# A change to a kernel

A Trainium2 kernel in raw Bass. Each change is traced through the code before it is run; then its result is given, and at the end why.

## The inputs

From the reference program:

~~~python
D_MODEL = 1024
BATCH = 1
SEQ = 256
DEPTH = 1
CHUNK = 64
D_MIX = D_MODEL
N_GROUPS = 4
GROUP_W = D_MIX // N_GROUPS
HEAD_DIM = 64
FOX_HEADS = GROUP_W // HEAD_DIM
FOX_DH = HEAD_DIM
Q_BLOCK = 128
FOX_BIAS_INIT = 2.0
GDN_HEADS = GROUP_W // HEAD_DIM
GDN_DK = HEAD_DIM
GDN_DV = HEAD_DIM
GDN_CONV = 4
HG_HEADS = GROUP_W // HEAD_DIM
HG_DK = HEAD_DIM
HG_DV = HEAD_DIM
HG_KW = HG_HEADS * HG_DK
GLA_HEADS = GROUP_W // HEAD_DIM
GLA_DV = HEAD_DIM
GLA_DK = HEAD_DIM // 2
GLA_KW = GLA_HEADS * GLA_DK
GLA_RANK = 16
GLA_NORM = 16.0
LA_BLOCK = 16
D_FF = ((8 * D_MODEL // 3 + 255) // 256) * 256
FFN_CONV = 3
EPS = 1e-6
IN_SIZES = (
    3 * GROUP_W, FOX_HEADS,
    3 * GROUP_W, GDN_HEADS, GDN_HEADS, GROUP_W,
    HG_KW, HG_KW, GROUP_W, GROUP_W,
    2 * GLA_KW, GROUP_W, GLA_RANK, GROUP_W,
)
IN_COLS = sum(IN_SIZES)
DEPTH_2 = 2
N_A_LAYERS = DEPTH_2 // 2
N_B_LAYERS = DEPTH_2 - N_A_LAYERS
CONV_WIDTH = 3
N_HEADS = 8
HEAD_DIM_2 = D_MODEL // (2 * N_HEADS)
def setup_inputs(seed=0):
    out = dict(first_inputs(seed))
    for name, value in second_inputs(seed + 1).items():
        if name != "x":
            out[name + "_2"] = value
    return out
def setup_inputs(seed=0):
    import zlib
    import numpy as np
    out = dict(_drawn_inputs(seed))
    spreads = {}
    factors = {'fox_b_f': 67.952, 'gla_b_gk': 3.324, 'ffn_conv_b': 2.87, 'g_pre_ple_2': 4.64}
    for name, (base, spread) in spreads.items():
        noise = np.random.default_rng([zlib.crc32(name.encode()), seed]).standard_normal(out[name].shape)
        drawn = base * np.exp(spread * noise) if base else spread * noise
        out[name] = jnp.asarray(drawn.astype(out[name].dtype))
    for name, factor in factors.items():
        out[name] = (out[name] * factor).astype(out[name].dtype)
    return out
~~~

## The kernel

This version passes the check below. Parts that the changes do not touch are left out, as marked.

~~~python
import math
from contextlib import ExitStack
import numpy as np
import concourse.bass as bass
from concourse import mybir
F = mybir.dt.float32
R = mybir.dt.float32r
I32 = mybir.dt.int32
ALU = mybir.AluOpType
ACT = mybir.ActivationFunctionType
AX = mybir.AxisListType.X
P = 128
TOK = 256
TT = TOK // P
D = 1024
KC = D // P
BLK = 2048
RING = 3
# ... lines 19 to 43 left out
SMALL = 28
# ... lines 45 to 49 left out
PC, N_PC = {}, 0
# ... lines 51 to 61 left out
PREP = ("norm1", "norm2", "pre_mix0", "pre_ffn0", "pre_ple0", "kv", "pre_ffn1", "pre_ple1")
# ... lines 63 to 65 left out
T_PARTS = 5
# ... lines 67 to 93 left out
def build(nc, weights, small_in, x_in, masks_in, ident_in, channel_in, row_in, w_gk_in, p_in, table_in,
# ... lines 95 to 98 left out
    with ExitStack() as ctx:
        sems = {}
        def sem(name):
            if name not in sems:
                sems[name] = ctx.enter_context(nc.semaphore(name))
            return sems[name]
        def sb(name, shape, dt=F):
            return ctx.enter_context(nc.sbuf_tensor(name, shape, dt))
        raw = sb("raw", [P, RING, BLK])
        w_hi = sb("w_hi", [P, RING, BLK], R)
        w_lo = sb("w_lo", [P, RING, BLK], R)
# ... lines 110 to 115 left out
        h_hi, h_lo = h_both[:, :, 0, :], h_both[:, :, 1, :]
        last_hi, last_lo = h_last[:, :, 0, :], h_last[:, :, 1, :]
        channel = sb("channel", [P, N_PC])
# ... lines 119 to 209 left out
        PS = ctx.enter_context(nc.psum_tensor("PS", [P, 8, 512], F))
# ... lines 211 to 256 left out
        sum_1 = sq[:, 0:512]
        r_1 = xn[:, 0, 768:1024]
        r_1_col = xn[:, 1, 768:772]
# ... lines 260 to 272 left out
        def ch(name, j=0):
            return channel[:, PC[name] + j:PC[name] + j + 1]
# ... lines 275 to 300 left out
        QUARTERS = [slice(HALF * q, HALF * (q + 1)) for q in range(4)]
# ... lines 302 to 313 left out
        raw_loaded = [sem(f"raw_loaded{s}") for s in range(RING)]
        hi_ready, lo_ready, block_used = sem("hi_ready"), sem("lo_ready"), sem("block_used")
        bank_summed, x_chunk = sem("bank_summed"), sem("x_chunk")
        hi_chunk, lo_chunk = sem("hi_chunk"), sem("lo_chunk")
# ... lines 318 to 327 left out
        gain_row = v_tok[:, 0, :]
        by_quarter = prod.rearrange("p c n -> p (c n)").rearrange("p (b n) -> p b n", b=4)
        sum_of_squares, norm_bias, norm_r = (att_stat[0][:, a:b] for a, b in ((0, 4), (4, 6), (6, 8)))
        def hi_at(p, c):
            return KC * p + c + 1
        def chunk_at(p, c):
            return KC * (p + (p > 5)) + c + 1
# ... lines 335 to 351 stand in the diff
                sp.wait_ge(lo_ready, n - RING + 1)
                sp.dma_start(raw[:, n % RING, :], weights[n - 1]).then_inc(raw_loaded[n % RING], 16)
            def weights_in_pieces(n):
                sp.wait_ge(lo_ready, n - RING + 1)
                for piece in range(3):
                    rows = slice(32 * piece, 32 * piece + 32)
                    sp.dma_start(raw[rows, n % RING, :], weights[n - 1][rows]).then_inc(sem("piece_loaded"), 16)
                    pieces[0] += 1
                    sp.wait_ge(sem("piece_loaded"), 16 * pieces[0])
                sp.dma_start(raw[96:P, n % RING, :], weights[n - 1][96:P]).then_inc(raw_loaded[n % RING], 16)
            pieces = [0]
            sp.dma_start(w_gk, w_gk_in).then_inc(sem("ident_and_channel"), 16)
            weights_in(3)
            sp.dma_start(row[:, :], row_in.partition_broadcast(P)).then_inc(sem("mix_inputs"), 16)
            sp.dma_start(masks, masks_in).then_inc(sem("mix_inputs"), 16)
# ... lines 367 to 373 left out
            with sp.Fori(5, 1 + whole) as i:
                for s in range(RING):
                    sp.wait_ge(lo_ready, RING * i + (s - RING + 1))
                    sp.dma_start(raw[:, s, :], weights[bass.ds(RING * i + (s - 1), 1)].rearrange("a p n -> (a p) n")) \
                        .then_inc(raw_loaded[s], 16)
            for n in range(RING + whole * RING, N_BLOCKS):
                weights_in(n)
            for b in range(4):
                t, half = divmod(b, 2)
                sp.wait_ge(x_chunk, 7 * KC + b + 1)
                sp.dma_start(out[t * P:(t + 1) * P, half * 512:(half + 1) * 512], by_quarter[:, b, :]).then_inc(sem("stored"), 16)
            sp.wait_ge(sem("stored"), 16 * 4)
        @block.gpsimd
        def _(pool):
# ... lines 388 to 394 left out
            pool.memset(zeros_r[:, :].bitcast(F), 0.0).then_inc(once("zeros")[0], 1)
# ... lines 396 to 413 left out
        def _(pe):
            def mm(o, lhs, rhs, start=True, stop=True):
                return pe.matmul(o, lhs, rhs, start=start, stop=stop)
            def block_ready(n):
                pe.wait_ge(hi_ready, n + 1)
                pe.wait_ge(lo_ready, n + 1)
            def columns(n0, slot, bank, operand, channel_major=True, middle=(), chunks=None):
                block_ready(n0)
                a_hi, a_lo = operand
                for f in range(2):
# ... lines 424 to 426 left out
                    for k in range(KC):
                        if chunks is not None and f == 0:
                            pe.wait_ge(lo_chunk, chunks + k)
# ... lines 430 to 444 left out
                last.then_inc(block_used, 1)
            def wide_columns(n0, slot, bank):
# ... lines 447 to 453 left out
                last.then_inc(block_used, 1)
            def add(o, lhs, rhs, start=False, stop=False):
                return pe.matmul(o, lhs, rhs, start=start, stop=stop, skip_group_check=True)
            def columns_by_chunk(p, n0, banks, operand):
                a_hi, a_lo = operand
                high, low = [(k, 0) for k in range(KC)], [(k, 1) for k in range(KC)]
# ... lines 460 to 462 left out
                for k, lo in order:
                    pe.wait_ge(lo_chunk if lo else hi_chunk, chunk_at(p, k) if lo else hi_at(p, k))
                    for j, bank in enumerate(banks):
# ... lines 466 to 469 left out
                        elif second:
                            pe.wait_ge(hi_ready, n0 + 2)
                        elif k == 1 and j == 0 and not lo:
                            pe.wait_ge(lo_ready, n0 + 2)
                            for f in range(2):
                                add(PS[:, banks[1], f * TOK:(f + 1) * TOK], w_lo[:, (n0 + 1) % RING, f * P:f * P + P], a_hi[:, 0, :])
                        for f in range(2):
                            at = k * 256 + f * P
                            o = PS[:, bank, f * TOK:(f + 1) * TOK]
                            if lo:
                                last = add(o, w_hi[:, slot, at:at + P], a_lo[:, k, :], False, k == KC - 1)
                                if k == KC - 1 and f == 1:
                                    last.then_inc(block_used, 1)
# ... lines 483 to 486 left out
            def columns_by_part(n0, bank, low_last, middle, chunks=None):
                slot = n0 % RING
                def part(w, lo, first=False, last=False):
                    for f in range(2):
                        o = PS[:, bank, f * TOK:(f + 1) * TOK]
                        for k in range(KC):
                            if chunks is not None and f == 0 and lo:
                                pe.wait_ge(lo_chunk, chunks + k)
# ... lines 495 to 500 left out
                pe.wait_ge(hi_ready, n0 + 1)
                part(w_hi, False, first=True)
                if low_last:
                    pe.wait_ge(lo_ready, n0 + 1)
                    part(w_lo, False)
                    middle()
                    part(w_hi, True, last=True).then_inc(block_used, 1)
                else:
                    part(w_hi, True)
                    middle()
                    pe.wait_ge(lo_ready, n0 + 1)
                    part(w_lo, False, last=True).then_inc(block_used, 1)
            def channel_rows(n0, slot, operand, k0, first, final, bank_of=lambda c: c // 2, signal=True, at_chunk=None,
# ... lines 514 to 528 left out
                last.then_inc(block_used, 1)
# ... lines 530 to 576 left out
            def last_layer(p, q):
                def token_major(slot, operand, k0, b, bank, first, final, high=True, low=True):
                    t, half = divmod(b, 2)
                    tok = slice(t * P, (t + 1) * P)
                    o = PS[:, bank, :]
                    for kk in range(2):
                        at = slice(kk * D + half * 512, kk * D + (half + 1) * 512)
                        hi, lo = (a[:, k0 + kk, tok] for a in operand)
# ... lines 585 to 598 left out
                last.then_inc(block_used, 1)
                n = STEP["ple_gate1"]
                gate = lambda j, b: token_major((n + j) % RING, operand_of(p + 1), 2 * j, b, b, j == 0, j == 3)
                for j in range(2):
                    pe.wait_ge(hi_chunk, hi_at(p + 1, 2 * j + 1))
                    pe.wait_ge(lo_chunk, chunk_at(p + 1, 2 * j + 1))
# ... lines 605 to 609 left out
                    last.then_inc(block_used, 1)
# ... lines 611 to 616 left out
                def turn_x(b):
                    t, half = divmod(b, 2)
# ... lines 619 to 621 left out
                for k in (2 * 2 + 1, KC - 1):
                    pe.wait_ge(hi_chunk, hi_at(p + 1, k))
                    pe.wait_ge(lo_chunk, chunk_at(p + 1, k))
                pe.wait_ge(hi_ready, n + 3)
                for b in range(2):
                    token_major((n + 2) % RING, operand_of(p + 1), 4, b, b, False, False, low=False)
                pe.wait_ge(lo_ready, n + 3)
                for b in range(2):
                    token_major((n + 2) % RING, operand_of(p + 1), 4, b, b, False, False, high=False)
                block_ready(n + 3)
# ... lines 632 to 658 left out
            def first_columns():
                def small_products(k):
                    if k == 0:
                        block_ready(0)
                    at = slice(k * SMALL, (k + 1) * SMALL)
                    o = PS[0:SMALL, 7, 0:TOK]
                    add(o, w_hi[:, 0, at], h_hi[:, k, :], k == 0)
                    add(o, w_lo[:, 0, at], h_hi[:, k, :])
                    last = add(o, w_hi[:, 0, at], h_lo[:, k, :], False, k == KC - 1)
# ... lines 668 to 691 stand in the diff
                pe.wait_ge(sem("proj_bank_read0"), 1)
                for t in range(TT):
                    last = pe.transpose(PS[:, 1, t * SMALL:(t + 1) * SMALL], small_t[:, t * P:(t + 1) * P],
                                        ident[0:SMALL, 0:SMALL])
                last.then_inc(sem("small_turned"), 1)
            def gk_product():
                for t in range(TT):
                    last = mm(PS[:, 2, t * P:(t + 1) * P], gk_t[:, t * P:(t + 1) * P], w_gk)
# ... lines 700 to 702 left out
            def project(n, f, ks=range(KC)):
                slot, bank = n % RING, bank_of_block(n)
                low_last = n == 2 or 4 <= n <= 7
                if f == 0 and ks[0] == 0:
                    if low_last:
                        pe.wait_ge(hi_ready, n + 1)
                    else:
                        block_ready(n)
                    if n > 4:
                        pe.wait_ge(sem(f"proj_bank_read{n % 2}"), {5: 1, 6: 2}.get(n, n // 2))
                tok = slice(f * P, (f + 1) * P)
                if low_last:
                    last = project_by_part(n, f, slot, bank)
                for k in () if low_last else ks:
                    if MIX_ORDER[n] in CHANNEL_MAJOR:
                        at = k * 256 + f * P
                        ws_hi, ws_lo = w_hi[:, slot, at:at + P], w_lo[:, slot, at:at + P]
                        o = PS[:, bank, f * TOK:(f + 1) * TOK]
                        add(o, ws_hi, h_hi[:, k, :], k == 0, False)
                        add(o, ws_hi, h_lo[:, k, :], False, False)
                        last = add(o, ws_lo, h_hi[:, k, :], False, k == KC - 1)
                    else:
                        at = slice(k * 256, (k + 1) * 256)
                        o = PS[:, bank, f * 256:(f + 1) * 256]
                        add(o, h_hi[:, k, tok], w_hi[:, slot, at], k == 0, False)
                        add(o, h_hi[:, k, tok], w_lo[:, slot, at], False, False)
                        last = add(o, h_lo[:, k, tok], w_hi[:, slot, at], False, k == KC - 1)
                if f == 1 and ks[-1] == KC - 1:
                    last.then_inc(block_used, 1)
            def project_by_part(n, f, slot, bank):
# ... lines 733 to 742 left out
                if f == 0:
                    pe.wait_ge(lo_ready, n + 1)
# ... lines 745 to 747 left out
            def quarter(n, q):
# ... lines 749 to 833 left out
            def gdn_state_in(c):
                t, half = divmod(c, 2)
# ... lines 836 to 847 left out
            def gdn_state_out(c):
                t, half = divmod(c, 2)
# ... lines 850 to 911 left out
            def la_exponents(k, part):
# ... lines 913 to 927 left out
                last.then_inc(sem("hg_exps" if part == 0 else "gla_exps"), 1)
# ... lines 929 to 955 left out
            def la_all():
# ... lines 957 to 961 left out
                quarter(BLOCK_OF["hg_g"], 0)
                la_exponents(1, 0)
                for lv in range(8):
# ... lines 965 to 967 left out
                    if lv < 3:
                        quarter(BLOCK_OF["hg_g"], lv + 1)
                    for q in {3: (0,), 4: (1,), 5: (2,), 6: (3,)}.get(lv, ()):
                        quarter(BLOCK_OF["gla_g"], q)
# ... lines 972 to 982 left out
                projected(pe, "hg_g")
                projected(pe, "gla_g")
                turn_mixed((0, 1))
                pe.wait_ge(sem("pairs_read"), 9)
                for h in range(8):
                    last = add(o(h, 1), a_top[:, la_top_unit(h), :], src(h, 0), False, True)
                last.then_inc(sem("la_out"), 1)
# ... lines 990 to 997 stand in the diff
            project(3, 0)
            project(3, 1)
            gates()
            project(4, 0)
            project(4, 1)
            project(5, 0)
            gdn_tokens((0, 1), 1)
            project(5, 1)
            gdn_tokens((2,), 2)
            project(6, 0)
            project(6, 1)
            gdn_channels()
            project(7, 0)
            gdn_grams()
            project(7, 1)
            project(8, 0)
            fills = [(8, 2), (8, 3), (9, 0), (9, 1), (9, 2), (9, 3), (10, 0), (10, 1), (10, 2), (10, 3)]
            for lv in range(5):
                gdn_cx(lv)
                quarter(*fills[2 * lv])
                gdn_xcx(lv)
                quarter(*fills[2 * lv + 1])
            gdn_solve()
            fox_turn()
            quarter(11, 0)
# ... lines 1023 to 1025 left out
            quarter(11, 1)
# ... lines 1027 to 1029 left out
            quarter(11, 2)
# ... lines 1031 to 1115 left out
            def ffn_and_ple(layer, p, q):
# ... lines 1117 to 1131 left out
                for j in range(4):
                    n = STEP[f"ple_gate{layer}"] + j
                    pe.wait_ge(hi_chunk, hi_at(p + 1, 2 * j + 1))
                    pe.wait_ge(lo_chunk, chunk_at(p + 1, 2 * j + 1))
# ... lines 1136 to 1225 left out
        def _(act):
# ... lines 1227 to 1233 left out
            def split(n, slot, lap, steady=True):
                act.wait_ge(raw_loaded[slot], 16 * lap)
                if steady:
                    act.wait_ge(block_used, n - (RING - 1))
                act.activation(w_hi[:, slot, :], raw[:, slot, :], ACT.Copy).then_inc(hi_ready, 1)
            def ahead(n):
                if n + 2 < N_BLOCKS:
                    split(n + 2, (n + 2) % RING, (n + 2) // RING + 1, n + 2 >= RING)
            def prepare(p, splits_between=()):
                hi = operand_of(p)[0]
                for b in range(4):
                    for c in (2 * b, 2 * b + 1):
                        if p:
                            act.wait_ge(x_chunk, KC * (p - 1) + c + 1)
                        act.activation(hi[:, c, :], x[:, c, :], ACT.Identity, scale=ch(PREP[p], c)).then_inc(hi_chunk, 1)
# ... lines 1249 to 1251 left out
            def prepare_led(p, query=lambda c: None):
                hi, row = operand_of(p)[0], KC * (p - 1)
                def high(c, updates):
                    act.wait_ge(x_chunk, row + updates)
                    act.activation(hi[:, c, :], x[:, c, :], ACT.Identity, scale=ch(PREP[p], c)).then_inc(hi_chunk, 1)
# ... lines 1257 to 1259 left out
                high(2, 1)
                high(3, 2)
                square(1, 2)
                high(4, 4)
# ... lines 1264 to 1266 left out
                high(5, 6)
                square(2, 6)
                query(2)
                query(3)
                high(6, 7)
                query(4)
                high(7, 8)
                square(3, 8)
                query(5)
# ... lines 1276 to 1298 stand in the diff
                at = 0
                for part in parts:
                    n = part.shape[1]
                    mark(act.activation(part, PS[:, bank, at:at + n], ACT.Ln, scale=1.0 / D, bias=eps[:, :]))
                    at += n
                act.wait_ge(own, count[0])
                if squared is not None:
                    mark(act.activation(squared, dst, ACT.Exp, scale=-1.0))
                    act.wait_ge(own, count[0])
                for part in parts:
                    ins = act.activation(part, part, ACT.Exp, scale=-0.5)
                ins.then_inc(sem("x_rstd"), 1)
            def squares_of_y(u, q, n_used):
# ... lines 1312 to 1316 left out
                act.wait_ge(block_used, n_used)
                act.activation(sq4[:, 3, TOK:512], PS[:, 3, TOK:512], ACT.Square).then_inc(sem("y_squares"), 1)
            def first_operand(p, q):
                act.activation(first_x, x[:, 0, :], ACT.Identity, scale=ch(PREP[p]))
                act.activation(second_x, x[:, 1, :], ACT.Identity, scale=ch(PREP[p], 1))
                act.activation(first_gain, ch("post", KC * q), ACT.Identity, scale=ch(PREP[p]))
                act.activation(second_gain, ch("post", KC * q + 1), ACT.Identity, scale=ch(PREP[p], 1))
            def rstd_y(q):
                act.wait_ge(sem("y_ms"), q + 1)
                link(act.activation(r_y, PS[:, 7, 0:TOK], ACT.Ln, scale=1.0 / D, bias=eps[:, :]))
                act.activation(r_y, r_y, ACT.Exp, scale=-0.5).then_inc(sem("y_rstd"), 1)
            def mixed_hi(banks):
                for b in banks:
# ... lines 1330 to 1342 stand in the diff
                    ins = act.activation(tokm[:, t, TOKM[MIX_ORDER[n]], :], PS[:, 4 + n % 2, t * GROUP:(t + 1) * GROUP],
                                         ACT.Copy, scale=r_1_col[:, 2 * t:2 * t + 1])
                ins.then_inc(sem(f"proj_bank_read{n % 2}"), 1)
            def gdn_last_tap(s, n):
                if s == 0:
                    act.wait_ge(sem("ident_and_channel"), 48)
                act.wait_ge(sem("gdn_scaled"), s + 1)
                for f in range(2):
                    ins = act.activation(chm[:, 2 * s + f, :], PS[:, bank_of_block(n), f * TOK:(f + 1) * TOK], ACT.Identity,
                                         scale=ch("gdn_conv", 3 * 6 + 2 * s + f))
                ins.then_inc(sem("gdn_last_tap"), 1)
            def gates():
                act.wait_ge(sem("mix_inputs"), 32)
                act.wait_ge(sem("small_turned"), 1)
                act.activation(small.rearrange("p t n -> p (t n)"), PS[:, 1, 0:TT * SMALL], ACT.Copy) \
                    .then_inc(once("small_ready")[0], 1)
                act.activation(level_masks[:, :, :], masks[:, 0:N_LEVEL_MASKS, :], ACT.Copy) \
# ... lines 1360 to 1366 left out
            def gate_exps():
# ... lines 1368 to 1370 left out
                for hh in range(2):
                    a = slice(64 * hh, 64 * hh + 64)
# ... lines 1373 to 1399 left out
            def rstd16(ready, done, scale, n=16):
# ... lines 1401 to 1403 left out
                act.activation(s, s, ACT.Exp, scale=-0.5).then_inc(once(done)[0], 1)
            def gdn_channels():
                act.wait_ge(sem("gdn_channel_major"), 1)
                act.activation(chm[:, 0:6, :].rearrange("p f n -> p (f n)"),
                               PS[:, 0:3, :].rearrange("p b n -> p (b n)"), ACT.Copy).then_inc(once("gdn_copied")[0], 1)
# ... lines 1409 to 1414 left out
            def gdn_cx(lv):
                act.wait_ge(sem("cx"), lv + 1)
                act.activation(flat(y_gd), PS[:, 2, 0:8 * HALF], ACT.Copy).then_inc(sem("cx_copied"), 1)
# ... lines 1418 to 1449 left out
            def fox_turn():
                act.wait_ge(sem("fox_turned"), 1)
                act.activation(flat(fq_t), PS[:, 6, :], ACT.Copy, scale=ch("fox_qn"))
                act.activation(flat(fk_t), PS[:, 7, :], ACT.Copy, scale=ch("fox_kn")).then_inc(once("fox_copied")[0], 1)
            def la_parts():
                act.wait_ge(sem("la_ready"), 1)
                act.activation(la_hi, la.rearrange("p t f n -> p t (f n)"), ACT.Copy).then_inc(sem("la_hi"), 1)
# ... lines 1457 to 1464 left out
            def fox_copy(r):
                act.wait_ge(sem("fox_probs_turned"), r + 1)
                act.activation(probs_t[:, 2 * r:2 * r + 2, :, :].rearrange("p h j n -> p h (j n)"), PS[:, 6:8, 0:3 * P],
                               ACT.Copy).then_inc(sem("fox_probs_copied"), 1)
# ... lines 1469 to 1472 left out
            def la_turn_keys():
                act.wait_ge(sem("hg_keys_turned"), 1)
                act.activation(flat(chm[:, 9:11, :]), PS[:, 2, :], ACT.Copy).then_inc(sem("la_keys"), 1)
            def la_exps(k, part):
                tfn = lambda v: v.rearrange("p (f t n) -> p t f n", t=TT, n=P)
                slot = 2 * (k % 2)
                if part == 0:
# ... lines 1480 to 1486 left out
                else:
                    act.wait_ge(sem("gla_exps"), k + 1)
                    src = PS[:, 6, :].rearrange("p (t l n) -> p l t n", l=2, n=P)
                    act.activation(w_lv[:, slot:slot + 2, 512:768].rearrange("p l (t n) -> p l t n", n=P), src, ACT.Exp) \
                        .then_inc(sem("level_exp"), 1)
            def la_diagonals():
                act.wait_ge(sem("pairs_read"), 7)
# ... lines 1494 to 1500 stand in the diff
            block_hi(4)
            gdn_last_tap(1, 2)
            block_hi(5)
            gate_exps()
            gdn_silu_qk()
            gdn_last_tap(2, 3)
            block_hi(6)
# ... lines 1508 to 1511 left out
            block_hi(7)
            tokens_from(BLOCK_OF["fox_k"])
            gdn_channels()
            block_hi(8)
# ... lines 1516 to 1518 left out
            block_hi(9)
            for lv in range(5):
                gdn_cx(lv)
                if lv == 0:
                    block_hi(10)
                if lv == 1:
                    rstd16("fox_sums", "fox_rstd", 1.0 / DH)
                    tokens_from(BLOCK_OF["hg_f"])
                    block_hi(11)
# ... lines 1528 to 1530 left out
                if lv == 3:
                    block_hi(12)
# ... lines 1533 to 1572 left out
            def ffn(f, p):
# ... lines 1574 to 1584 left out
                def low_part(bank, n_used, copied):
                    act.wait_ge(block_used, n_used)
                    if not isinstance(copied, int) or copied > 1:
                        act.wait_ge(sem("parts_added"), copied - 1)
                    act.activation(low, PS[:, bank:bank + 2, TOK:512], ACT.Copy).then_inc(sem("low_copied"), 1)
# ... lines 1590 to 1599 left out
                def hid_part(q, odd):
                    act.wait_ge(sem("hidden_ready"), q + (PAIRS * f + 1))
                    act.activation(hid[odd][0], hidden, ACT.Copy).then_inc(sem("hidden_hi"), 1)
# ... lines 1603 to 1626 left out
                if f:
                    act.wait_ge(sem("p_loaded"), 16 * f)
                    act.activation(p_hi, p_tok, ACT.Copy).then_inc(sem("p_hi"), 1)
# ... lines 1630 to 1640 left out
            def low_part(bank, n_used, copied):
                act.wait_ge(block_used, n_used)
                act.wait_ge(sem("parts_added"), copied - 1)
                act.activation(low, PS[:, bank:bank + 2, TOK:512], ACT.Copy).then_inc(sem("low_copied"), 1)
            for i in range(4):
# ... lines 1646 to 1667 left out
                act.activation(act_hi[:, 2 * i:2 * i + 2, :], hidden, ACT.Copy).then_inc(sem("sc_hi"), 1)
# ... lines 1669 to 1674 left out
            act.activation(bias_row, PS[0:N_HEADS, 6, 0:N_DIST], ACT.Copy).then_inc(once("bias_rows")[0], 1)
            prepare_led(3)
            def ffn_and_ple(layer, p, q):
# ... lines 1678 to 1682 left out
                act.wait_ge(block_used, n)
# ... lines 1684 to 1691 left out
                act.activation(proj_67, PS[:, 7, :], ACT.Copy).then_inc(sem("proj_copied"), 1)
# ... lines 1693 to 1698 left out
                def sigmoid(part):
                    act.wait_ge(sem("ple_z"), part + 1)
# ... lines 1701 to 1712 left out
            def proj_copy(b):
                act.activation(by_quarter[:, b, :], PS[:, 4 + b, :], ACT.Copy).then_inc(sem("proj_copied"), 1)
# ... lines 1715 to 1746 left out
            def query_hi(c):
                act.activation(h_hi[:, c, :], x[:, c, :], ACT.Identity, scale=ch("pre_mix1", c)).then_inc(sem("query_hi"), 1)
# ... lines 1749 to 1759 left out
            def copy_weights(h):
# ... lines 1761 to 1764 left out
                act.activation(flat(at_wt[:, h % 4, :, :]), PS[:, bank, 0:384], ACT.Copy).then_inc(sem("att_copied"), 1)
            def values(j):
                idx = ATT_ORDER.index(("v", j))
                act.wait_ge(block_used, a0 + idx + 1)
# ... lines 1769 to 1781 left out
            def head_hi(j):
                if j == 0:
                    act.wait_ge(block_used, a0 + 9)
# ... lines 1785 to 1843 left out
        def _(dve):
# ... lines 1845 to 1857 left out
            def split(n, slot):
                dve.wait_ge(hi_ready, n + 1)
                tt(w_lo[:, slot, :], raw[:, slot, :], w_hi[:, slot, :].bitcast(F), ALU.subtract).then_inc(lo_ready, 1)
            def ahead(n):
                if n + 2 < N_BLOCKS:
                    split(n + 2, (n + 2) % RING)
            pair = lambda b: PS[:, b, :].rearrange("p (c n) -> p c n", c=2)
            def chunk_lo(p, c):
                hi, lo = operand_of(p)
                dve.wait_ge(hi_chunk, hi_at(p, c))
                stt(lo[:, c, :], x[:, c, :], ch(PREP[p], c), hi[:, c, :].bitcast(F), ALU.mult, ALU.subtract) \
                    .then_inc(lo_chunk, 1)
            def sum_of_three(p, dst):
                dve.wait_ge(sem("x_squares"), 4 * p + 2)
                link(tt(dst, sq4[:, 0, :], sq4[:, 1, :], ALU.add))
                dve.wait_ge(sem("x_squares"), 4 * p + 3)
                link(tt(dst, dst, sq4[:, 2, :], ALU.add))
            def sum_of_last(p, dst):
                dve.wait_ge(sem("x_squares"), 4 * p + 4)
                mark(tt(dst, dst, sq4[:, 3, :], ALU.add))
            def fold_sum(dst):
                settle()
                tt(dst[:, 0:TOK], dst[:, 0:TOK], dst[:, TOK:512], ALU.add).then_inc(sem("x_sum"), 1)
            def fold_rounded(dst):
                settle()
                near, far = dst[:, 0:TOK], dst[:, TOK:512]
                mark(tt(sum_hi[:, :], near, far, ALU.add))
                link(tt(near, near, far, ALU.add))
                tt(sum_lo[:, :], near, sum_hi[:, :].bitcast(F), ALU.subtract).then_inc(sem("x_sum"), 1)
            def mixed_lo(banks):
                for b in banks:
# ... lines 1889 to 1917 stand in the diff
            def sigmoid_rest(v):
                link(ts(v, v, 1.0, None, ALU.add))
                dve.reciprocal(v, v)
            def gates_in():
                dve.wait_ge(*once("small_ready"))
                dve.wait_ge(sem("mix_inputs"), 32)
                tt(gate_z, small[:, :, 16:24], row[:, 0:8].rearrange("p (o n) -> p o n", o=1).to_broadcast([P, TT, 8]),
                   ALU.add).then_inc(once("gates_z")[0], 1)
            def gates():
                dve.wait_ge(*once("gates_exp"))
                mark(stt(lf, gate_z[:, :, 0:4], 0.0, gate_l[:, :, 0:4], ALU.min, ALU.subtract))
# ... lines 1929 to 1936 left out
            def gate_parts():
# ... lines 1938 to 1941 left out
                mark(tt(nlf_lo[:, :, :], nlf, nlf_hi[:, :, :].bitcast(F), ALU.subtract))
                mark(tt(ngd_lo[:, :, :], ngd, ngd_hi[:, :, :].bitcast(F), ALU.subtract))
# ... lines 1944 to 1959 left out
            def gdn_scale(s, n):
                dve.wait_ge(block_used, n + 1)
                tt(pair(bank_of_block(n)), pair(bank_of_block(n)), units(r_1, 2), ALU.mult).then_inc(sem("gdn_scaled"), 1)
# ... lines 1963 to 1974 left out
            def hg_queries():
                n = BLOCK_OF["hg_q"]
                dve.wait_ge(block_used, n + 1)
                tt(chm[:, 6:8, :], pair(bank_of_block(n)), units(r_1, 2), ALU.mult).then_inc(sem(f"proj_bank_read{n % 2}"), 1)
            def gla_queries_and_keys():
                n = BLOCK_OF["gla_qk"]
                dve.wait_ge(block_used, n + 1)
                stt(chm[:, 8, :], PS[:, 4 + n % 2, 0:TOK], 32.0 ** -0.5, r_1, ALU.mult, ALU.mult)
                tt(chm[:, 11, :], PS[:, 4 + n % 2, TOK:512], r_1, ALU.mult).then_inc(sem(f"proj_bank_read{n % 2}"), 1)
# ... lines 1984 to 2019 left out
            def gdn_first_inverse():
# ... lines 2021 to 2025 left out
                tt(inv_t, inv_t, pair_t_odd, ALU.subtract).then_inc(sem("inv_t_ready"), 1)
# ... lines 2027 to 2031 left out
            def gdn_xcx(lv):
                flat = lambda v: v.rearrange("p u n -> p (u n)")
                if lv < 4:
                    dve.wait_ge(sem("xcx"), lv + 1)
                    tt(flat(inv), flat(inv), PS[:, 0, 0:8 * HALF], ALU.subtract).then_inc(sem("inv_ready"), 1)
# ... lines 2037 to 2047 left out
            def gdn_state_in(c):
                t, half = divmod(c, 2)
# ... lines 2050 to 2058 left out
            def gdn_state_out(c):
                t, half = divmod(c, 2)
# ... lines 2061 to 2150 left out
            def la_parts():
                dve.wait_ge(sem("la_hi"), 1)
                tt(la_lo[:, :, :, :].rearrange("p t f n -> p t (f n)"), la.rearrange("p t f n -> p t (f n)"), la_hi.bitcast(F),
                   ALU.subtract).then_inc(sem("la_split"), 1)
# ... lines 2155 to 2159 left out
            def la_all():
# ... lines 2161 to 2189 left out
                for lv in range(8):
# ... lines 2191 to 2203 left out
                    if lv == 6:
                        gate_gains(0, 2)
                        gdn_gate()
                        block_lo(16)
            def block_lo(n):
                split(n, n % RING)
            def half_lo(n, half):
                dve.wait_ge(hi_ready, n + 1)
                part = slice(half * BLK // 2, (half + 1) * BLK // 2)
                ins = tt(w_lo[:, n % RING, part], raw[:, n % RING, part], w_hi[:, n % RING, part].bitcast(F), ALU.subtract)
# ... lines 2214 to 2220 stand in the diff
            gates()
            gate_parts()
            gk_logs()
            gdn_scale(1, 2)
            block_lo(4)
            gdn_taps(1, 2)
            gate_products()
            gdn_scale(2, 3)
            block_lo(5)
# ... lines 2230 to 2232 left out
            block_lo(6)
            gdn_norms()
            block_lo(7)
            block_lo(8)
# ... lines 2237 to 2239 left out
            block_lo(9)
            for lv in range(5):
                if lv < 4:
                    gdn_next_block(lv)
                if lv == 4:
                    gla_queries_and_keys()
                    block_lo(11)
# ... lines 2247 to 2285 left out
            def chunk_done(u, c, n_used):
                if c < 6:
                    dve.wait_ge(bank_summed, bank_sum(u, c // 2 + 1))
                else:
                    dve.wait_ge(block_used, n_used)
# ... lines 2291 to 2311 left out
            def add_post(u, q, y, banks_first=False, between=None):
                scaled, done = sem("y_scaled"), [T_PARTS * q]
                dve.wait_ge(sem("y_rstd"), q + 1)
                def scale(b, half=None):
                    if half is None:
                        tt(y_scaled[b], y(b), units(r_y, 2), ALU.mult).then_inc(scaled, 1)
                    else:
                        tt(y_scaled[b][:, half, :], y(b)[:, half, :], r_y, ALU.mult).then_inc(scaled, 1)
# ... lines 2320 to 2323 left out
                lo = (lambda c: chunk_lo(u + 1, c)) if u < 7 else (lambda c: None)
# ... lines 2325 to 2371 left out
            def led_chunks(u, q, y, scale, update):
                scaled, hi = sem("y_scaled"), operand_of(u + 1)[0]
                def early(c, gain, prepared):
                    dve.wait_ge(scaled, T_PARTS * q + c + 1)
                    stt(hi[:, c, :], y_scaled[0][:, c, :], gain, prepared, ALU.mult, ALU.add).then_inc(hi_chunk, 1)
                def lo(c, updates=0):
# ... lines 2378 to 2382 left out
                def update_half(c):
                    settle()
                    stt(x[:, c, :], y_scaled[c // 2][:, 0, :], ch("post", KC * q + c), x[:, c, :], ALU.mult, ALU.add).then_inc(x_chunk, 1)
# ... lines 2386 to 2409 left out
            def sum_of_y(q):
                done = sem("y_sum")
                if q in (0, 3):
# ... lines 2413 to 2415 left out
                    tt(sum_y[:, 0:TOK], sum_y[:, 0:TOK], sq4[:, 3, 0:TOK], ALU.add).then_inc(done, 1)
                    dve.wait_ge(sem("y_squares"), y_square(q, 4))
                    tt(sum_y[:, TOK:512], sq4[:, 2, 0:TOK], sq4[:, 2, TOK:512], ALU.add).then_inc(done, 1)
# ... lines 2419 to 2428 left out
                tt(total, total, sq4[:, 3, TOK:512], ALU.add).then_inc(done, 1)
# ... lines 2430 to 2439 left out
            def ffn(f, p):
# ... lines 2441 to 2444 left out
                def read(z, bank, done, q, n_used):
                    dve.wait_ge(block_used, n_used)
                    tt(z, pair(bank), units(r_x[:, 0:TOK], 2), ALU.mult).then_inc(done, 1)
                    dve.wait_ge(done, q + (PAIRS * f + 1))
                def read_wide(z, bank, done, q, n_used, copied):
                    dve.wait_ge(block_used, n_used)
# ... lines 2451 to 2453 left out
                    tt(z, z, units(r_x[:, 0:TOK], 2), ALU.mult).then_inc(done, 1)
                    dve.wait_ge(done, q + (PAIRS * f + 1))
# ... lines 2456 to 2466 left out
                def hid_part(q, odd):
                    dve.wait_ge(sem("hidden_hi"), q + (PAIRS * f + 1))
                    tt(hid[odd][1], hidden, hid[odd][0].bitcast(F), ALU.subtract).then_inc(sem("hidden_split"), 1)
# ... lines 2470 to 2497 left out
                if f:
                    dve.wait_ge(sem("p_hi"), f)
                    tt(p_lo, p_tok, p_hi.bitcast(F), ALU.subtract).then_inc(sem("p_split"), 1)
# ... lines 2501 to 2512 left out
            def add_parts(z, bank, n_used, copied):
                dve.wait_ge(block_used, n_used)
# ... lines 2515 to 2517 left out
            for i in range(4):
                n = n0 + 3 * i
                ahead(n)
                if i == 0:
# ... lines 2522 to 2524 left out
                    dve.wait_ge(block_used, n + 1)
                    tt(s_gate, pair(SC_BANKS[0][0]), units(r_x2, 2), ALU.mult).then_inc(sem("sc_gc"), 1)
                    dve.wait_ge(sem("sc_gc"), 1)
                    dve.wait_ge(block_used, n + 2)
# ... lines 2529 to 2546 left out
                dve.wait_ge(block_used, n + 3)
# ... lines 2548 to 2560 left out
            def ffn_and_ple(layer, p, q):
# ... lines 2562 to 2583 left out
                def product(b, half=None):
                    dve.wait_ge(sem("gate_sigmoid"), 5 * layer + (b + 1 if half is None else b + half + 1))
# ... lines 2586 to 2594 left out
                def last_square(half):
                    dve.wait_ge(sem("ple_product"), 4 + half)
                    v = prod[:, 6 + half, :]
                    tt(sq4[:, 3, half * TOK:(half + 1) * TOK], v, v, ALU.mult).then_inc(sem("last_y_squares"), 1)
                slot = (n + 5) % RING
                dve.wait_ge(raw_loaded[slot], 16 * ((n + 5) // RING + 1))
                dve.wait_ge(block_used, n + 5 - (RING - 1))
                dve.tensor_copy(w_hi[:, slot, :], raw[:, slot, :]).then_inc(hi_ready, 1)
# ... lines 2603 to 2616 left out
            def last_products(z, q):
                quarter = lambda v: v.rearrange("p c n -> p (c n)")
                def product(b):
                    dve.wait_ge(sem("gate_sigmoid"), 5 + b + 1)
                    tt(by_quarter[:, b, :], quarter(z[b]), by_quarter[:, b, :], ALU.mult).then_inc(sem("ple_product"), 1)
# ... lines 2622 to 2651 left out
            for c in range(KC):
                dve.wait_ge(sem("query_hi"), c + 1)
                stt(h_lo[:, c, :], x[:, c, :], ch("pre_mix1", c), h_hi[:, c, :].bitcast(F), ALU.mult, ALU.subtract) \
                    .then_inc(lo_chunk, 1)
# ... lines 2656 to 2665 left out
            def keys(j):
                idx = ATT_ORDER.index(("k", j))
                dve.wait_ge(block_used, a0 + idx + 1)
                tt(k_t[:, 2 * j:2 * j + 2, :], pair(ATT_BANK[idx]), units(r_x[:, 0:TOK], 2), ALU.mult).then_inc(sem("kq_read"), 1)
            def queries(j):
                idx = ATT_ORDER.index(("q", j))
                dve.wait_ge(block_used, a0 + idx + 1)
# ... lines 2673 to 2709 left out
            def head_lo(j):
                dve.wait_ge(sem("heads_hi"), j + 1)
                stt(h_lo[:, 2 * j:2 * j + 2, :], q_t[:, 2 * j:2 * j + 2, :], ch("subln"), h_hi[:, 2 * j:2 * j + 2, :].bitcast(F),
                    ALU.mult, ALU.subtract).then_inc(sem("heads_split"), 1)
# ... lines 2714 to 2797 left out
        for part in (1, 2, 0):
# ... lines 2799 to 2880 left out
~~~

## The check

Each version is built for the chip and then run in the instruction-level simulator with its race detector on. The run must end, and the outputs must be finite and agree with the reference within bounds. A version can fail by a data race, a semaphore race, a deadlock, NaN or inf, wrong values, a read of memory that it has not written, or a refusal by the build. The simulator fills memory that was never written with NaN and refuses most reads of bytes that still belong to an earlier tile.

## Change 1, to the kernel above

~~~diff
--- before.py
+++ after.py
@@ -335,17 +335,13 @@
         block = ctx.enter_context(nc.Block())
         @block.sync
         def _(sp):
-            sp.dma_start(channel[:, 0:KC], channel_in[:, 0:KC]).then_inc(sem("gains_loaded"), 16)
-            for b in range(4):
-                sp.dma_start(x[:, 2 * b:2 * b + 2, :], x_in[:, 2 * b:2 * b + 2, :]).then_inc(sem(f"x_loaded{b}"), 16)
-                quarter = slice(b * BLK // 4, (b + 1) * BLK // 4)
-                sp.dma_start(raw[:, 1, quarter], weights[0][:, quarter]) \
-                    .then_inc(sem(f"x_loaded{b}") if b < 3 else raw_loaded[1], 16)
-                if b == 0:
-                    sp.dma_start(raw[:, 0, 0:KC * SMALL], small_in).then_inc(raw_loaded[0], 16)
-            for half, done in enumerate((sem("half_loaded"), raw_loaded[2])):
-                part = slice(half * BLK // 2, (half + 1) * BLK // 2)
-                sp.dma_start(raw[:, 2, part], weights[1][:, part]).then_inc(done, 16)
+            def first_block(a, b, loaded):
+                sp.dma_start(raw[:, 1, a * 256:b * 256], weights[0][:, a * 256:b * 256]).then_inc(loaded, 16)
+            first_block(0, 2, sem("w_loaded0"))
+            first_block(2, 4, sem("w_loaded1"))
+            sp.dma_start(raw[:, 0, 0:KC * SMALL], small_in).then_inc(raw_loaded[0], 16)
+            first_block(4, KC, raw_loaded[1])
+            sp.dma_start(raw[:, 2, :], weights[1]).then_inc(raw_loaded[2], 16)
             sp.dma_start(ident[:, :], ident_in).then_inc(sem("ident_and_channel"), 16)
             sp.dma_start(channel[:, KC:N_PC], channel_in[:, KC:N_PC]).then_inc(sem("ident_and_channel"), 16)
             def weights_in(n):
@@ -668,24 +664,29 @@
                     if k == KC - 1:
                         last.then_inc(block_used, 1)
                 for k in range(KC):
-                    if k % 2 == 0 and k < 6:
+                    at = [slice(k * 256 + f * P, k * 256 + (f + 1) * P) for f in range(2)]
+                    o = [PS[:, 5, f * TOK:(f + 1) * TOK] for f in range(2)]
+                    pe.wait_ge(hi_chunk, k + 1)
+                    if k in (0, 2):
+                        pe.wait_ge(sem("quarter_hi"), k // 2 + 1)
+                    if k == 4:
+                        pe.wait_ge(hi_ready, 2)
+                    for f in range(2):
+                        add(o[f], w_hi[:, 1, at[f]], h_hi[:, k, :], k == 0 and f == 0)
+                    if k in (0, 2):
                         pe.wait_ge(sem("quarter_lo"), k // 2 + 1)
-                    for lo in range(2):
-                        pe.wait_ge(lo_chunk if lo else hi_chunk, k + 1)
-                        if k == 6 and lo == 0:
-                            block_ready(1)
-                        a = h_lo if lo else h_hi
-                        for f in range(2):
-                            at = slice(k * 256 + f * P, k * 256 + (f + 1) * P)
-                            o = PS[:, 5, f * TOK:(f + 1) * TOK]
-                            last = add(o, w_hi[:, 1, at], a[:, k, :], k == 0 and f == 0 and lo == 0, k == KC - 1 and lo == 1)
-                            if lo == 0:
-                                add(o, w_lo[:, 1, at], a[:, k, :])
-                    if k >= 2 and k < KC - 1:
-                        small_products(k - 2)
-                small_products(KC - 3)
-                small_products(KC - 2)
-                small_products(KC - 1)
+                    if k == 4:
+                        pe.wait_ge(lo_ready, 2)
+                    for f in range(2):
+                        add(o[f], w_lo[:, 1, at[f]], h_hi[:, k, :])
+                    pe.wait_ge(lo_chunk, k + 1)
+                    for f in range(2):
+                        last = add(o[f], w_hi[:, 1, at[f]], h_lo[:, k, :], False, k == KC - 1)
+                    if k == 3:
+                        for j in range(4):
+                            small_products(j)
+                for j in range(4, KC):
+                    small_products(j)
                 last.then_inc(block_used, 1)
             def turn_small():
                 pe.wait_ge(sem("ident_and_channel"), 48)
@@ -990,8 +991,8 @@
             pe.wait_ge(*once("zeros"))
             keep_busy(13, 4)
             first_columns()
+            project(2, 0)
             mean_of_x(0, 6, sum_1, True)
-            project(2, 0)
             turn_small()
             gk_product()
             project(2, 1)
@@ -1276,23 +1277,29 @@
                 query(6)
                 query(7)
             def first_chunks():
+                def high(c):
+                    act.activation(h_hi[:, c, :], x[:, c, :], ACT.Identity, scale=ch(PREP[0], c)).then_inc(hi_chunk, 1)
+                def weights_hi(a, b, done):
+                    act.activation(w_hi[:, 1, a * 256:b * 256], raw[:, 1, a * 256:b * 256], ACT.Copy).then_inc(done, 1)
+                for b in range(2):
+                    act.wait_ge(sem(f"x_loaded{b}"), 16)
+                    high(2 * b)
+                    act.wait_ge(sem(f"w_loaded{b}"), 16)
+                    weights_hi(2 * b, 2 * b + 2, sem("quarter_hi"))
+                    high(2 * b + 1)
+                act.wait_ge(raw_loaded[0], 16)
+                act.activation(w_hi[:, 0, 0:KC * SMALL], raw[:, 0, 0:KC * SMALL], ACT.Copy).then_inc(hi_ready, 1)
+                act.wait_ge(sem("x_loaded2"), 16)
+                high(4)
+                act.wait_ge(raw_loaded[1], 16)
+                weights_hi(4, KC, hi_ready)
+                for c in range(5, KC):
+                    high(c)
+                act.wait_ge(raw_loaded[2], 16)
+                act.activation(w_hi[:, 2, 0:BLK // 2], raw[:, 2, 0:BLK // 2], ACT.Copy).then_inc(sem("quarter_hi"), 1)
+                act.activation(w_hi[:, 2, BLK // 2:BLK], raw[:, 2, BLK // 2:BLK], ACT.Copy).then_inc(hi_ready, 1)
                 for b in range(4):
-                    act.wait_ge(sem(f"x_loaded{b}"), 32 if b < 3 else 16)
-                    if b == 3:
-                        act.wait_ge(raw_loaded[1], 16)
-                    quarter = slice(b * BLK // 4, (b + 1) * BLK // 4)
-                    act.activation(w_hi[:, 1, quarter], raw[:, 1, quarter], ACT.Copy) \
-                        .then_inc(sem("quarter_hi") if b < 3 else hi_ready, 1)
-                    for c in (2 * b, 2 * b + 1):
-                        act.activation(h_hi[:, c, :], x[:, c, :], ACT.Identity, scale=ch(PREP[0], c)).then_inc(hi_chunk, 1)
-                    if b == 1:
-                        act.wait_ge(raw_loaded[0], 16)
-                        act.activation(w_hi[:, 0, 0:KC * SMALL], raw[:, 0, 0:KC * SMALL], ACT.Copy).then_inc(hi_ready, 1)
                     act.activation(sq4[:, b, :], flat(x[:, 2 * b:2 * b + 2, :]), ACT.Square).then_inc(sem("x_squares"), 1)
-                act.wait_ge(sem("half_loaded"), 16)
-                act.activation(w_hi[:, 2, 0:BLK // 2], raw[:, 2, 0:BLK // 2], ACT.Copy).then_inc(sem("quarter_hi"), 1)
-                act.wait_ge(raw_loaded[2], 16)
-                act.activation(w_hi[:, 2, BLK // 2:BLK], raw[:, 2, BLK // 2:BLK], ACT.Copy).then_inc(hi_ready, 1)
             def rstd_x(p, bank, dst, squared=None):
                 act.wait_ge(sem("x_ms"), p + 1)
                 parts = dst if isinstance(dst, tuple) else (dst,)
@@ -1330,13 +1337,18 @@
                     act.wait_ge(sem("mixed_turned"), b + 1)
                     act.activation(flat(act_hi[:, 2 * b:2 * b + 2, :]), PS[:, 4 + b, :], ACT.Copy).then_inc(sem("mixed_hi"), 1)
             flat = lambda v: v.rearrange("p u n -> p (u n)")
+            for at, n in ((0, 2), (2, 2)):
+                act.dma_start(x[:, at:at + n, :], x_in[:, at:at + n, :]).then_inc(sem(f"x_loaded{at // 2}"), 16)
+            act.dma_start(channel[:, 0:KC], channel_in[:, 0:KC]).then_inc(sem("gains_loaded"), 16)
+            act.dma_start(x[:, 4:KC, :], x_in[:, 4:KC, :]).then_inc(sem("x_loaded2"), 16)
             act.preload_act_table_set(TABLES)
             act.wait_ge(sem("gains_loaded"), 16)
             act.wait_ge(*once("eps_set"))
-            first_chunks()
-            rstd_x(0, 6, (r_1, r_1_col))
             def block_hi(n):
                 split(n, n % RING, n // RING + 1)
+            first_chunks()
+            block_hi(3)
+            rstd_x(0, 6, (r_1, r_1_col))
             def tokens_from(n):
                 act.wait_ge(block_used, n + 1)
                 for t in range(TT):
@@ -1494,7 +1506,6 @@
                 act.activation(a_la[0:CHUNK, :, 0:CHUNK], a_packed[0:CHUNK, :, :], ACT.Copy)
                 act.activation(a_la[CHUNK:P, :, CHUNK:P], a_packed[CHUNK:P, :, :], ACT.Copy) \
                     .then_inc(sem("diagonals_spread"), 1)
-            block_hi(3)
             gdn_last_tap(0, 1)
             gates()
             gk_logs()
@@ -1889,29 +1900,30 @@
                     dve.wait_ge(sem("mixed_hi"), b + 1)
                     tt(act_lo[:, 2 * b:2 * b + 2, :], pair(4 + b), act_hi[:, 2 * b:2 * b + 2, :].bitcast(F), ALU.subtract) \
                         .then_inc(sem("mixed_split"), 1)
-            for b in range(4):
-                quarter = slice(b * BLK // 4, (b + 1) * BLK // 4)
-                if b < 3:
-                    dve.wait_ge(sem("quarter_hi"), b + 1)
-                else:
-                    dve.wait_ge(hi_ready, 2)
-                tt(w_lo[:, 1, quarter], raw[:, 1, quarter], w_hi[:, 1, quarter].bitcast(F), ALU.subtract) \
-                    .then_inc(sem("quarter_lo") if b < 3 else lo_ready, 1)
+            def first_lo(a, b, done):
+                tt(w_lo[:, 1, a * 256:b * 256], raw[:, 1, a * 256:b * 256], w_hi[:, 1, a * 256:b * 256].bitcast(F), ALU.subtract) \
+                    .then_inc(done, 1)
+            for b in range(2):
+                dve.wait_ge(sem("quarter_hi"), b + 1)
+                first_lo(2 * b, 2 * b + 2, sem("quarter_lo"))
                 chunk_lo(0, 2 * b)
                 chunk_lo(0, 2 * b + 1)
-                if b == 1:
-                    dve.wait_ge(hi_ready, 1)
-                    tt(w_lo[:, 0, 0:KC * SMALL], raw[:, 0, 0:KC * SMALL], w_hi[:, 0, 0:KC * SMALL].bitcast(F), ALU.subtract) \
-                        .then_inc(lo_ready, 1)
-                if b == 2:
-                    sum_of_three(0, sum_1)
-            sum_of_last(0, sum_1)
-            fold_sum(sum_1)
-            dve.wait_ge(sem("quarter_hi"), 4)
+            dve.wait_ge(hi_ready, 1)
+            tt(w_lo[:, 0, 0:KC * SMALL], raw[:, 0, 0:KC * SMALL], w_hi[:, 0, 0:KC * SMALL].bitcast(F), ALU.subtract) \
+                .then_inc(lo_ready, 1)
+            dve.wait_ge(hi_ready, 2)
+            first_lo(4, KC, lo_ready)
+            for c in range(4, KC):
+                chunk_lo(0, c)
+            dve.wait_ge(sem("quarter_hi"), 3)
             tt(w_lo[:, 2, 0:BLK // 2], raw[:, 2, 0:BLK // 2], w_hi[:, 2, 0:BLK // 2].bitcast(F), ALU.subtract)
             dve.wait_ge(hi_ready, 3)
             tt(w_lo[:, 2, BLK // 2:BLK], raw[:, 2, BLK // 2:BLK], w_hi[:, 2, BLK // 2:BLK].bitcast(F), ALU.subtract) \
                 .then_inc(lo_ready, 1)
+            sum_of_three(0, sum_1)
+            sum_of_last(0, sum_1)
+            fold_sum(sum_1)
+            split(3, 0)
             dve.wait_ge(sem("x_rstd"), 1)
             dve.wait_ge(block_used, 1)
             tt(small_t, PS[0:SMALL, 7, 0:TOK], r_1[0:SMALL, :], ALU.mult).then_inc(sem("proj_bank_read0"), 1)
@@ -2214,7 +2226,6 @@
                 if half:
                     ins.then_inc(lo_ready, 1)
             gdn_scale(0, 1)
-            block_lo(3)
             gates_in()
             gdn_taps(0, 1)
             gk_logits()
~~~

### Trace

1. Hunks, in order.
   - SP: channel and x loads leave. `raw[:, 1]` arrives in three DMAs (`w_loaded0`, `w_loaded1`, `raw_loaded[1]`), and slot 2 in one.
   - PE `first_columns`: waits are reordered, `small_products(0..3)` run after k = 3, and 4..7 run after the loop.
   - PE main: `project(2, 0)` goes ahead of `mean_of_x`.
   - ACT `first_chunks`: new order, with the squares last.
   - ACT queue: four DMAs for x and the gains. `block_hi(3)` moves ahead of `rstd_x(0, ...)`, and its old call is removed.
   - DVE: low parts are regrouped, the sums come later, `split(3, 0)` precedes the `x_rstd` wait, and `block_lo(3)` is removed.

2. Loads. Is every byte of x, gains and slot 1 covered before it is read? x chunks 0-1, 2-3 and 4-7 signal `x_loaded0`, `x_loaded1` and `x_loaded2` with 16 each. ACT waits 16 on each before `high(0)`, `high(2)` and `high(4)`, and on `gains_loaded` before all of them. Slot 1 columns 0:512 and 512:1024 are guarded by `w_loaded0` and `w_loaded1`, and 1024:2048 by `raw_loaded[1]` at 16. Each semaphore has one DMA up to that value. SP and ACT may both issue plain DMAs, so this is covered.

3. Semaphore counts on the split path. `quarter_hi` becomes 1 and 2 from slot 1 and 3 from slot 2's first half; DVE waits 1, 2, 3. `hi_ready`: slot 0 gives 1, slot 1 gives 2, slot 2 gives 3. `lo_ready` follows as 1, 2, 3 in the same slot order. SP's `weights_in(3)` waits `lo_ready >= 1`, so raw slot 0 is refilled after both its readers finished. `raw_loaded[0]` then reaches 32, the value that `split(3, 0, 2)` expects. The counts agree.

4. PE operands in the loop. At k = 0, PE waits `hi_chunk >= 1` and `quarter_hi >= 1`, then `quarter_lo >= 1` and `lo_chunk >= 1`. At k = 2 the weight waits are 2. At k = 4 they are `hi_ready >= 2` and `lo_ready >= 2`. At k = 7 they are `hi_chunk >= 8` and `lo_chunk >= 8`. Every operand of bank 5 is ready. Start is set only for k = 0, f = 0; the Trainium skill says the bank's bits are then clear and later disjoint columns overwrite, so f = 1 is right too. `small_products(0)` does `block_ready(0)`.

5. Deadlock? PE needs eight `lo_chunk`, which DVE gives before any sum. ACT's `block_hi(3)` needs `block_used >= 1`, from `first_columns`, and the SP load, which needs `lo_ready >= 1`. DVE's `split(3, 0)` needs `hi_ready >= 4`, from ACT. `project(2, 0)` needs `hi_ready` and `lo_ready` at 3, both issued before those waits. `mean_of_x` needs the sums, which DVE makes from squares that ACT emits before `block_hi(3)`. There is no cycle.

6. Does `project(2, 0)` disturb bank 6? Its `bank_of_block` is left out. The old order put it right after the mean with no printed wait for ACT's read of bank 6, so sharing that bank would have been a conflict in the passing version; a different bank is implied. The new order adds no PS access beyond that swap, so nothing printed speaks against it.

7. Who protects slot 0 of `w_hi` from the moved `block_hi(3)`? Its guard is `act.wait_ge(block_used, n - (RING - 1))`, which is `block_used >= 1`. There are two increments in `first_columns`. One is inside `small_products` at k = 7. The other is the outer `last.then_inc(block_used, 1)`. The `last` inside `small_products` is local to that function, so the outer name still holds the k = 7, f = 1 matmul of block 1 into bank 5.

8. That matmul is issued before `small_products(4)` to `small_products(7)`. The Trainium skill's TensorE page says matmuls start and complete in program order. So `block_used` becomes 1 when block 1's last matmul completes, and 2 only when the small product at k = 7 completes. The value 1 therefore says nothing about small products 4..7: twelve matmuls that still read `w_hi[:, 0, at]` and `w_lo[:, 0, at]` at columns 112:224.

9. Was this closed before by another line? Formerly `block_hi(3)` came after `rstd_x(0, ...)`, whose first line is `act.wait_ge(sem("x_ms"), p + 1)`. `x_ms` belongs to `mean_of_x`, issued by PE after all of `first_columns`. In-order PE completion made that wait cover small products 4..7. The move takes that wait away from in front of block 3.

10. Is there another path now? ACT's earlier waits in `first_chunks` are only on loads. `raw_loaded[0] >= 32` depends on SP's `lo_ready >= 1`, reached before small product 0. The squares wait on nothing. So ACT's write of `w_hi[:, 0, 0:2048]` is ordered only after block 1's k = 7 matmul and is unordered with the small products' reads of columns 112:224.

11. DVE's `split(3, 0)` also moved ahead of `x_rstd`. It waits `hi_ready >= 4`, which inherits only `block_used >= 1`; its own earlier waits are on ACT's `hi_ready`, `quarter_hi` and squares. Its write to `w_lo[:, 0, :]` is likewise unordered with the reads of `w_lo[:, 0, at]`. The read of PS bank 7 by `small_t` stays behind `x_rstd`, and is safe.

12. Weighing: loads, counts, bank 5 groups and progress hold. By modelled time ACT may well reach block 3 after the small products, since it has two half-block copies and four squares to do, so values may come out right. The missing order does not depend on that. The forecast is a data race on slot 0 of `w_hi`, then `w_lo`, reported by the race detector. The remaining doubt is whether the detector flags accesses that do not overlap in time.

Verdict before the run: it fails with a data race (chance of passing: 12 in 100).

### Result

The version failed with a data race.

~~~text
RaceCondition: Single-core race (core 0)
WRITE(w_hi) without proper synchronization with prior op READ(w_hi) which is PE instruction #76, but this WRITE is only synchronized with PE instructions through #73.
Prior Instruction I-273 :  PE Matmult out=[dt.float32@PS_set+3584:[[4096, 28], [1, 256]]] in=[dt.float32r@h_store_set+2312:[[4112, 128], [1, 256]], dt.float32r@w_hi_set+112:[[6144, 128], [1, 28]]] start_tensor_calc=False stop_tensor_calc=False tile_size=(128, 32) tile_position=(0, 0) 
Current Instruction I-6452 : ACT Activation wait:S[block_used]>=1 out=[dt.float32r@w_hi_set:[[6144, 128], [1, 2048]]] in=[dt.float32@raw_set:[[6144, 128], [1, 2048]], 0, 1, 0] func=ActivationFunctionType.Copy  update:S[hi_ready]++1
~~~

## Trying a fix

Steps 7, 8 and 10 found it: instruction #73 is block 1's last matmul, which raises `block_used` to 1; #76 is small product 4 (columns from 112, bank 7). The moved `block_hi(3)` must await 2, the last small product's count; `split(3, 0)` then inherits it through `hi_ready`.

~~~diff
--- before.py
+++ after.py
@@ -1348,4 +1348,5 @@
                 split(n, n % RING, n // RING + 1)
             first_chunks()
+            act.wait_ge(block_used, 2)
             block_hi(3)
             rstd_x(0, 6, (r_1, r_1_col))
~~~

Count 2 comes from small product 7, after every read of slot 0, so both ACT's and DVE's writes are ordered. `first_columns` needs nothing that ACT emits after this wait, so no cycle arises; later `block_used` counts stay as they were. The read of bank 7 behind `dve.wait_ge(block_used, 1)` is covered too, through `hi_ready`. The remaining risk is a second race behind the first, likeliest around the swapped `project(2, 0)`, whose bank is left out. Chance of passing: 85 in 100.

The patched version passed the check.

The pass confirms that a wait for 2 orders both writes of slot 0 after the small products, and that the swapped `project(2, 0)` brings no second failure in this check; the patched version was not run on a chip. The patch cures the fault. It gives up only the overlap of block 3's two splits into slot 0, ACT's and then DVE's, with small products 4 to 7, which still read that slot. `dve.wait_ge(block_used, 1)` still names the early count and could be 2.

## Why change 1 failed

The deciding rule is in the message: a write must be synchronized with the prior read. Before the change `rstd_x(0, ...)` stood ahead of `block_hi(3)`, and its wait on `x_ms` likely supplied that order; the body of `mean_of_x` is left out. The Trainium skill's overview calls unsynchronized concurrent access to one memory a real hazard, so a chip could read wrong weights; not run.

The trace in hindsight. The forecast was right; steps 7 to 10 decided it. The twelve matmuls of step 8 recount correctly (4 × 3): eight of them read `w_hi` and four read `w_lo`. Step 11's list of DVE waits omits `hi_chunk` in `chunk_lo`, which ACT also signals, so its finding stands. Step 6 guessed the bank of `project(2, 0)` from left-out lines, and step 9 rested on the unprinted body of `mean_of_x`. The message states its test in terms of synchronization and does not say whether the two accesses overlapped in time, so it answers step 12's doubt about the detector only in part. The DVE race of step 11 was not reported, and the patched version removes it too.

To carry over. When a buffer refill is moved ahead of another wait on its engine, find which instruction raises the count it still waits for, and check that every earlier reader of the slot is that instruction, completes before it (as a matmul issued before it on PE does), or is ordered before the refill by another wait that remains; a helper's local `last` does not update the caller's.
